# A change to a kernel

A Trainium2 kernel in raw Bass. Each change is traced through the code before it is run; then its result is given, and at the end why.

## The inputs

From the reference program:

~~~python
D_MODEL = 1024
BATCH = 1
SEQ = 256
DEPTH = 1
N_META = 16
CONV_DIM = 512
CONV_WIDTH = 31
N_HEADS = 8
QK_NOPE_DIM = 64
QK_ROPE_DIM = 32
QK_HEAD_DIM = QK_NOPE_DIM + QK_ROPE_DIM
V_HEAD_DIM = 64
Q_LORA_RANK = 256
KV_LORA_RANK = 128
ROPE_THETA = 10000.0
Q_BLOCK = 128
N_BRANCHES = 2
N_EXPERTS = 32
TOP_K = 4
D_FF = 1024
SWIGLU_LIMIT = 7.0
SWIGLU_ALPHA = 1.702
MOE_BLOCK = 256
NORM_EPS = 1e-6
NEG_INF = -1e30
COLS_CONV = 2 * CONV_DIM
COLS_Q = Q_LORA_RANK
COLS_KV = KV_LORA_RANK + QK_ROPE_DIM
COLS_GATE = N_BRANCHES * D_MODEL
IN_COLS = COLS_CONV + COLS_Q + COLS_KV + COLS_GATE
SPLITS = (COLS_CONV, COLS_CONV + COLS_Q, COLS_CONV + COLS_Q + COLS_KV)
kernel_name = 'hybrid_meta_conv_mla_moe_layer'
_drawn_inputs = setup_inputs
def setup_inputs(seed: int = 0) -> dict:
    key = jax.random.key(seed)
    ks = jax.random.split(key, 32)
    f32 = jnp.float32
    def w(k, shape, fan_in):
        return jax.random.normal(k, shape, f32) * (fan_in ** -0.5)
    def gain(k, shape):
        return 1.0 + 0.02 * jax.random.normal(k, shape, f32)
    def bias(k, shape, s=0.02):
        return s * jax.random.normal(k, shape, f32)
    Dp = DEPTH
    return {
        'x': jax.random.normal(ks[0], (BATCH, SEQ, D_MODEL), f32),
        'meta_tokens': jax.random.normal(ks[1], (N_META, D_MODEL), f32),
        'attn_norm_w': gain(ks[2], (Dp, D_MODEL)),
        'w_in': w(ks[3], (Dp, D_MODEL, IN_COLS), D_MODEL),
        'conv_dw_w': w(ks[4], (Dp, CONV_WIDTH, CONV_DIM), CONV_WIDTH),
        'conv_dw_b': bias(ks[5], (Dp, CONV_DIM)),
        'conv_ln_w': gain(ks[6], (Dp, CONV_DIM)),
        'conv_ln_b': bias(ks[7], (Dp, CONV_DIM)),
        'conv_pw2_w': w(ks[8], (Dp, CONV_DIM, D_MODEL), CONV_DIM),
        'q_a_norm_w': gain(ks[9], (Dp, Q_LORA_RANK)),
        'w_q_b': w(ks[10], (Dp, Q_LORA_RANK, N_HEADS * QK_HEAD_DIM), Q_LORA_RANK),
        'kv_a_norm_w': gain(ks[11], (Dp, KV_LORA_RANK)),
        'w_kv_b': w(ks[12], (Dp, KV_LORA_RANK, N_HEADS * (QK_NOPE_DIM + V_HEAD_DIM)), KV_LORA_RANK),
        'q_norm_w': gain(ks[13], (Dp, QK_HEAD_DIM)),
        'k_norm_w': gain(ks[14], (Dp, QK_HEAD_DIM)),
        'w_o_mla': w(ks[15], (Dp, N_HEADS * V_HEAD_DIM, D_MODEL), N_HEADS * V_HEAD_DIM),
        'gate_b': bias(ks[16], (Dp, COLS_GATE)),
        'w_out': w(ks[17], (Dp, D_MODEL, D_MODEL), D_MODEL),
        'ffn_norm_w': gain(ks[18], (Dp, D_MODEL)),
        'router_w': w(ks[19], (Dp, D_MODEL, N_EXPERTS), D_MODEL),
        'router_b': bias(ks[20], (Dp, N_EXPERTS), 0.01),
        'w_gate_up': w(ks[21], (Dp, N_EXPERTS, D_MODEL, 2 * D_FF), D_MODEL),
        'b_gate_up': bias(ks[22], (Dp, N_EXPERTS, 2 * D_FF)),
        'w_down': w(ks[23], (Dp, N_EXPERTS, D_FF, D_MODEL), D_FF),
        'b_down': bias(ks[24], (Dp, N_EXPERTS, D_MODEL)),
    }
def setup_inputs(seed=0):
    import zlib
    import numpy as np
    out = dict(_drawn_inputs(seed))
    spreads = {}
    factors = {'kv_a_norm_w': 3.008,
     'q_norm_w': 4.393,
     'k_norm_w': 3.296,
     'gate_b': 3.162,
     'b_gate_up': 5.309,
     'b_down': 6.093}
    for name, (base, spread) in spreads.items():
        noise = np.random.default_rng([zlib.crc32(name.encode()), seed]).standard_normal(out[name].shape)
        drawn = base * np.exp(spread * noise) if base else spread * noise
        out[name] = __import__('jax').numpy.asarray(drawn.astype(out[name].dtype))
    for name, factor in factors.items():
        out[name] = (out[name] * factor).astype(out[name].dtype)
    return out
~~~

## The kernel

This version passes the check below. Parts that the changes do not touch are left out, as marked.

~~~python
from contextlib import ExitStack
import numpy as np
import concourse.bass as bass
from concourse import mybir
F32 = mybir.dt.float32
BF16 = mybir.dt.bfloat16
I32 = mybir.dt.int32
U32 = mybir.dt.uint32
ALU = mybir.AluOpType
ACT = mybir.ActivationFunctionType
AX_X = mybir.AxisListType.X
P = 128
D = 1024
KD = D // P
SEQ = 256
# ... lines 16 to 18 left out
CT = CONV // P
TAPS = 31
PAD = TAPS - 1 - META
H = 8
# ... lines 23 to 29 left out
E = 32
# ... lines 31 to 34 left out
EXTRA = SEQ * TOPK // SLOTS
GC, GR = 4, 2
DC, DR = 2, 4
PER, RING10 = GC + DC, 10
ROUND = 5
SIDE = [0, 1, 0, 1, 2]
# ... lines 41 to 44 left out
C_ID, C_ONE, C_TRI, C_MASK, C_IOTA, C_RK, C_RQ, C_SEL, C_END = 0, 128, 256, 384, 656, 913, 1009, 1073, 1107
C_ODD = 1105
R_ATTN, R_DWB, R_LNW, R_LNB, R_QA, R_KVA, R_GB, R_FFN, R_END = 0, 8, 12, 16, 20, 22, 23, 39, 47
# ... lines 48 to 68 left out
def bank_plan():
# ... lines 70 to 73 left out
    add("pa", 0, "pa_ready", 1)
# ... lines 75 to 78 left out
    add("par", 5, "par_ready", 1)
# ... lines 80 to 114 left out
def gate_up_piece(n, c):
    if n == E - 1:
        return PER * n - 1 + c
    return PER * n - 2 + c if n else c
def down_piece(n, h):
    if n == E - 1:
        return PER * n + 4 + h
    if n == E - 2:
        return PER * n + 4 + 5 * h
    return PER * n + 8 + h
ORDER = {gate_up_piece(n, c): (n, c) for n in range(E) for c in range(GC)}
ORDER.update({down_piece(n, h): (n, GC + h) for n in range(E) for h in range(DC)})
EARLY = {RING10: [1, 2, None], **{RING10 + i: [2 + i, None] for i in range(1, 2 * GC)}}
EARLY_WORDS = {k: [0, 1024, 2048, 4096] if k == RING10 else [0, 2048, 4096] for k in EARLY}
ALONE = [gate_up_piece(3, 3)]
# ... lines 130 to 136 stand in the diff
        slot, paired = k % RING10, in_pairs(*piece_number(k))
        if not (paired and slot % 2) and k not in ALONE:
            counts[slot] += 16
        table[k] = counts[slot]
        if paired and slot % 2:
            table[k - 1, "pair"] = counts[slot - 1]
    return table, counts
def piece_use(n, h):
    return down_piece(n, h) + 1
def layer(nc, a, out):
    plan, turns = bank_plan()
    ctx = ExitStack()
    with ctx:
        named = {}
        def sem(name):
            named[name] = ctx.enter_context(nc.semaphore(name))
            return named[name]
        GU, DN, W = 16384, 8192, 12248
        arena = ctx.enter_context(nc.sbuf_tensor("arena", [P, 2 * GU + DN + W], F32))
        psum = ctx.enter_context(nc.psum_tensor("psum", [P, 8, 512], F32))
# ... lines 157 to 164 left out
        pair_gu = [grid(slot_at[i], 2 * GR, 2 * FF) for i in range(0, RING10, 2)]
        pair_dn = [grid(slot_at[i], 2 * DR, D) for i in range(0, RING10, 2)]
        slot_dn = [grid(at, DR, D) for at in slot_at]
        RING = 6
        win = [grid(A0 + CHUNK + 2048 * s, KD, 256) for s in range(RING)]
        at = A0
        hnT = grid(at, KD, L); at += KD * L
        qnT = grid(at, 2, SEQ); at += 2 * SEQ
        ckvn = words(at, L); at += L
        sqq = grid(at, 2, SEQ); at += 2 * SEQ
# ... lines 175 to 177 left out
        wo = grid(D0, 4, D)
        pw2 = grid(D0 + 4096, 4, D)
        xpos = grid(B0, 3, D)
        junk = words(B0 + 3072, D)
        head_sq = [words(B0, 3 * H * HD), words(B0 + 3 * H * HD, 2 * H * HD)]
        gT = grid(B0, 16, SEQ)
        hc = grid(B0 + 4096, CT, PAD + L)
        sqc = grid(B0 + 4096, CT, SEQ)
        half_mix = grid(B0 + 5248, 2, SEQ)
        lnsum = grid(B0 + 5760, 2, SEQ)
        rsb = words(B0 + 6272, L)
        rsb2 = words(B0 + 6272 + L, SEQ)
        at = B0 + 8192
# ... lines 191 to 198 left out
        at = W0 + C_END
        par = words(at, R_END); at += R_END
        dw = words(at, TAPS * CT); at += TAPS * CT
        small = words(at, 384); at += 384
        WB = at
# ... lines 204 to 219 left out
        mixT = grid(WB + 1024, KD, SEQ)
        h1 = grid(WB + 3072, 2, D)
        at = WB + 5248
        at += D
        bias_gu = words(at, FF).bitcast(BF16); at += FF
        ov_s = words(at, 320)
        rwt = grid(at, KD, E); at += KD * E
# ... lines 227 to 232 left out
        pick = [words(at + 32 * i, 32).bitcast(BF16) for i in range(ROUND - 1)] + [words(WB + 5184, 32).bitcast(BF16)]; at += 128
        xe = [grid(at, KD, SLOTS), grid(WB + 5504, KD, SLOTS), grid(at + 512, KD, SLOTS)]; at += 1024
        sT = [grid(at, 2, P), grid(WB + 6016, 2, P), grid(at + 256, 2, P)]; at += 512
        fnw = words(at, KD); at += KD
# ... lines 237 to 239 left out
        bias_dn = [words(W0 + C_MASK, 256).bitcast(BF16), tk[:, 128:384].bitcast(BF16)]
        PARTS = 3 * E
        staged = words(slot_at[3], 3 * D)
        xn3 = words(WB, 3072).bitcast(BF16).rearrange("p (t s d) -> p t s d", t=2, s=3)
        remains = xe[0].rearrange("p k s -> p (k s)").rearrange("p (b n) -> p b n", b=2)
        at = WB + 3072
        g_s = words(at, 512); at += 512
        aT = grid(at, 4, P); at += 512
        a_s = words(at, 512); at += 512
        y_s = words(at, 512); at += 512
        sg = y_s
        ysb = grid(slot_at[2], 4, 512)
        x_end = words(slot_at[3], D)
# ... lines 253 to 269 left out
        bank_full = [sem(f"bank_full{b}") for b in range(8)]
        dve_step, act_step, pool_step = sem("dve_step"), sem("act_step"), sem("pool_step")
        in_ident, in_const, in_attn, in_rows, in_cols = (sem(n) for n in ("in_ident", "in_const", "in_attn", "in_rows", "in_cols"))
        in_x = [sem(f"in_x{t}") for t in range(3)]
        in_win = [sem(f"in_win{s}") for s in range(RING)]
        in_wqb, in_wkvb, in_wo, in_pw2 = sem("in_wqb"), sem("in_wkvb"), sem("in_wo"), sem("in_pw2")
        in_norm = sem("in_norm")
        in_wout, in_res, in_router, in_bias = sem("in_wout"), sem("in_res"), sem("in_router"), sem("in_bias")
# ... lines 278 to 283 stand in the diff
                     "kraw_ready qraw_ready ksq_ready qsq_ready khvar_ready khroot_ready qhvar_ready qhroot_ready k_ready q_ready "
                     "kT_ready qT_ready max_ready exp_ready prob_ready probT_ready gT_ready gates_ready oT_ready conv_step "
                     "lnsum_ready lncent_ready lnsq_ready lnvar_ready lnroot_ready lny_ready silu_ready ymix_ready mix_ready "
                     "h1_ready ssq_ready rest_ready h1root_ready hT_ready hT_last "
# ... lines 288 to 294 stand in the diff
        TR = [P, P, META]
        def places(t):
            first = META + t * P if t < 2 else 0
            return slice(first, first + TR[t])
        pieces = ["kv", "q"] + [("c", j) for j in range(CT)] + [("g", j) for j in range(8)]
# ... lines 300 to 302 left out
        piece_at = {name: (i % RING, 16 * sum(len(win_parts[pieces[k]]) for k in range(i % RING, i + 1, RING)))
                    for i, name in enumerate(pieces)}
# ... lines 305 to 315 left out
        def _(sp):
# ... lines 317 to 319 left out
            def load_win(i):
                slot, name = i % RING, pieces[i]
                if i >= RING:
                    sp.wait_ge(*piece_used[pieces[i - RING]])
                src = w_in.rearrange("(k p) c -> p k c", p=P)
                for to, frm, n in win_parts[name]:
                    sp.dma_start(win[slot][:, :, to:to + n], src[:, :, frm:frm + n]).then_inc(in_win[slot], 16)
# ... lines 327 to 344 left out
            for i in range(10, len(pieces)):
                load_win(i)
            def load(e, piece, slot, words=None, landed=None):
                w = weights_gu if piece < GC else weights_dn
                src = w[e:e + 1] if isinstance(e, int) else w[bass.ds(e, 1)]
                if piece < GC:
                    if isinstance(e, int) and e == 0:
                        src = src[:, piece * GR * P:(piece + 1) * GR * P, :].rearrange("a (j p) f -> p (a j) f", j=GR)
                    else:
                        src = src[:, piece // 2 * 4 * P:(piece // 2 + 1) * 4 * P, :].rearrange(
                            "a (p j) f -> p (a j) f", j=4)[:, piece % 2 * GR:(piece % 2 + 1) * GR, :]
                else:
                    h = piece - GC
                    src = src.rearrange("a (p j) f -> p (a j) f", j=2 * DR)[:, h * DR:(h + 1) * DR, :]
                to = slot_gu[slot] if piece < GC else slot_dn[slot]
                if words:
                    width = 2 * FF if piece < GC else D
                    rows_in = slice(words[0] // width, -(-words[1] // width))
                    cols_in = slice(words[0] % width, (words[1] - 1) % width + 1)
                    to, src = to[:, rows_in, cols_in], src[:, rows_in, cols_in]
                sp.dma_start(to, src).then_inc(landed or in_slot[slot], 16)
            def load_early(k):
                for i, value in enumerate(EARLY[k]):
                    if value:
                        sp.wait_ge(S.part_used, value)
                    else:
                        sp.wait_ge(S.used, k - RING10 + 1)
                    load(*piece_number(k), k % RING10, EARLY_WORDS[k][i:i + 2], in_early[k] if value else None)
            def load_pair(e, piece, slot):
                w = weights_gu if piece < GC else weights_dn
                src = w[e:e + 1] if isinstance(e, int) else w[bass.ds(e, 1)]
                if piece < GC:
                    src = src[:, piece // 2 * 4 * P:(piece // 2 + 1) * 4 * P, :].rearrange("a (p j) f -> p (a j) f", j=4)
                else:
                    src = src.rearrange("a (p j) f -> p (a j) f", j=2 * DR)
                to = pair_gu if piece < GC else pair_dn
                sp.dma_start(to[slot // 2], src).then_inc(in_slot[slot], 16)
            def load_last():
                src = weights_dn[E - 1].rearrange("(p j) f -> p j f", j=2 * DR)[:, DR:2 * DR, :]
                slot = (E * PER - 1) % RING10
                for j in range(DR):
                    sp.dma_start(slot_dn[slot][:, j, :], src[:, j, :]).then_inc(in_last[j], 16)
            def load_piece(k):
                load(*piece_number(k), k % RING10)
# ... lines 389 to 415 left out
            def next_pieces(ks, used=0, expert=0):
                for k in ks:
                    e, piece = piece_number(k)
                    paired = in_pairs(e, piece)
                    if k in EARLY:
                        load_early(k)
                        continue
# ... lines 423 to 429 stand in the diff
                    else:
                        load_last()
            period, turns = ROUND * PER, (E - 2) // ROUND
            next_pieces(range(RING10, RING10 + period))
            with sp.Fori(0, turns - 2) as it:
                next_pieces(range(RING10 + period, RING10 + 2 * period), period * it, ROUND * it)
            next_pieces(range(RING10 + period * (turns - 1), PER * E))
            sp.wait_ge(S.used, piece_use(E - 3, DC - 1))
            sp.dma_start(x_end, x[0:P, :]).then_inc(in_end, 16)
            sp.wait_ge(S.overflow_ready, 1)
            count = sp.value_load(ovni[0:1, :], min_val=0, max_val=EXTRA)
            with sp.If(count > 0):
                with sp.Fori(0, count) as j:
                    e = sp.value_load(ove[0:1, bass.ds(j, 1)], min_val=0, max_val=E - 1)
# ... lines 444 to 453 stand in the diff
            nc.gpsimd.memset(small, 1.0).then_inc(S.cols_clear, 1)
            pool.wait_ge(S.cols_clear, 1)
            nc.gpsimd.memset(eps, EPS).then_inc(S.cols_clear, 1)
            nc.gpsimd.memset(idle, 0.0).then_inc(S.cols_clear, 1)
# ... lines 458 to 475 left out
            parts = [(bias_gu, 0, 2 * FF), (bias_dn[0], 2 * FF, 512), (bias_dn[1], 2 * FF + 512, 512)]
            done = 0
            for level in range(3):
                rows_in = slice(0, E * (3 - level))
# ... lines 480 to 492 left out
        def _(pe):
            mm = nc.tensor.matmul
            def fill(job):
# ... lines 496 to 499 left out
                return psum[:, bank, :]
            def filled(job, ins):
                ins.then_inc(bank_full[plan[job][0]], 1)
            def busy(bank, times, n):
# ... lines 504 to 514 stand in the diff
                pe.wait_ge(S.xs_ready, i + 1)
                b = fill(job)
                for k in range(4 if t < 2 else 8):
                    kt = 4 * c + k
                    last = nc.tensor.transpose(b[:, r * k:r * (k + 1)], xpos[0:r, t, kt * P:(kt + 1) * P],
                                               ident[0:r, 0:r])
                filled(job, last)
            def project(b, piece, c0, m, n0, n):
                slot, value = piece_at[piece]
                pe.wait_ge(in_win[slot], value)
                for k in range(KD):
                    last = mm(b, win[slot][:, k, c0:c0 + m], hnT[:, k, n0:n0 + n], start=(k == 0),
                              stop=(k == KD - 1))
# ... lines 528 to 535 left out
            for k in range(KD):
                g = k % 4
                last = mm(b[ROPE * g:ROPE * (g + 1), 0:L], win[piece_at["kv"][0]][:, k, P:P + ROPE], hnT[:, k, :],
# ... lines 539 to 541 left out
            b = fill("par")
            nc.tensor.transpose(b[:, 0:R_END], rows[0:R_END, 0, :], ident[0:R_END, 0:R_END])
            filled("par", nc.tensor.transpose(b[:, 128:128 + TAPS * CT], rows[0:TAPS * CT, 1, :],
                                              ident[0:TAPS * CT, 0:TAPS * CT]))
            b = fill("q")
            for j in range(2):
                last = project(b[:, j * SEQ:(j + 1) * SEQ], "q", P * j, P, META, SEQ)
# ... lines 549 to 555 left out
            filled("ssk", mm(fill("ssk")[:, 0:L], ones, sqk, start=True, stop=True))
            pe.wait_ge(S.squares, 2)
            b = fill("ssq")[:, 0:SEQ]
            for j in range(2):
                last = mm(b, ones, sqq[:, j, :], start=(j == 0), stop=(j == 1))
# ... lines 561 to 564 left out
            for t in range(3):
                for c in range(2):
                    rows_of = ckvn[:, places(t)] if t < 2 else ckvn4
                    filled(("kvb", t, c), mm(fill(("kvb", t, c)), rows_of, wkvb[:, c * 512:(c + 1) * 512], start=True,
# ... lines 569 to 607 left out
            def gate_tile(s, first, last):
                b = fill(("gate", s)) if first == 0 else psum[:, plan["gate", s][0], :]
                slot, value = piece_at["g", s // 2]
                pe.wait_ge(in_win[slot], value)
# ... lines 612 to 620 left out
            def values(p):
# ... lines 622 to 628 left out
                for i in range(2):
                    mm(y[i][:, P:SEQ], v[:, 1, vh[i]], turned[i][:, 2 * P:3 * P], start=False, stop=False,
                       skip_group_check=True)
# ... lines 632 to 673 left out
            def total(t, c):
                return psum[:, 2 * t + c, :]
# ... lines 676 to 684 left out
            def turn_state(part):
                t, c, n = part
                pe.wait_ge(S.h1_ready, OUT_PARTS.index(part) + 1)
# ... lines 688 to 703 left out
            def residual(t, c, first, last):
                mm(total(t, c)[:, first:last], ident, h1[:, t, c * 512 + first:c * 512 + last], start=(first == 0), stop=False,
                   skip_group_check=True)
# ... lines 707 to 721 left out
            filled(("rank", 0), mm(small_bank[:, RANK + E:RANK + 2 * E], ones, maskt[:, 0, :], start=False, stop=False,
                                   skip_group_check=True))
# ... lines 724 to 744 left out
            filled(("rank", 1), mm(small_bank[:, RANK + E:RANK + 2 * E], tri, maskt[:, 1, :], start=False, stop=True,
                                   skip_group_check=True))
            residual(1, 1, 0, 512)
            filled(("xe", 0), gather_first(1, 0, GR))
            gather_first(1, GR, KD).then_inc(S.gathered, 1)
# ... lines 750 to 752 left out
            G, U, X, Y = (psum[:, bank, :] for bank in range(4, 8))
            def gather(n, i):
                pe.wait_ge(S.built, n + 1)
                pe.wait_ge(S.split_ready, 2 * GC)
                pe.wait_ge(S.sT_ready, n)
                for k in range(KD):
                    for t in range(2):
                        for part in range(3):
                            last = mm(X[:, k * SLOTS:(k + 1) * SLOTS], xn3[:, t, part, k * P:(k + 1) * P],
                                      ph[i][:, t, :], start=(t == 0 and part == 0), stop=(t == 1 and part == 2))
# ... lines 763 to 769 left out
            def channels(y, half):
                return y.rearrange("p (q h r) -> p h q r", h=DC, r=DR)[:, half]
            def biases(n, p, first):
# ... lines 773 to 776 left out
                for half in range(2):
                    for o, b in ((0, G), (1, U)):
                        last = mm(b[64 * half:64 * half + 64, :], pick[p][0:PARTS, :],
                                  channels(bias_gu[0:PARTS, o * FF:(o + 1) * FF], half), start=first, stop=not first)
                return last
            def gate_up_part(i, c, piece, first=False, last_stops=True, parts=()):
                slot, loads, early = piece
                pe.wait_ge(in_slot[slot], loads)
                if early:
                    pe.wait_ge(*early)
                for j in range(GR):
                    k = GR * c + j
                    for o, b in ((0, G), (FF, U)):
                        for half in range(2):
                            last = mm(b[64 * half:64 * half + 64, :], xe[i][:, k, :],
                                      channels(slot_gu[slot][:, j, o:o + FF], half),
                                      start=(k == 0 and first), stop=(k == KD - 1 and last_stops))
# ... lines 794 to 796 left out
            def gate_up(n, i, pieces, parts=()):
                pe.wait_ge(S.xe_ready, n + 1)
                for c in range(GC):
                    gate_up_part(i, c, pieces[c], parts=parts).then_inc(S.used, 1)
            def turn_act(n, b=Y):
                pe.wait_ge(S.act_ready, n + 1)
                cols_of = a_s.rearrange("p (q j) -> p j q", j=DR)
                for j in range(DR):
                    last = nc.tensor.transpose(b[:, j * P:(j + 1) * P], cols_of[:, j, :], ident)
                last.then_inc(S.aT_done, 1)
# ... lines 807 to 826 stand in the diff
                                      stop=(h == DC - 1 and j == DR - 1))
                    last.then_inc(S.used, 1)
            def scatter(n, i):
                pe.wait_ge(S.y_ready, n + 1)
                for t in range(2):
                    for c in range(2):
# ... lines 833 to 838 stand in the diff
                early = (in_early[k], 16 * len(EARLY.get(k, [0, 0])) - 16) if k in in_early else None
                return k % RING10, loaded[k] + per_turn[k % RING10] * turn, early
            def gu_of(n, turn=0):
                return [landed(gate_up_piece(n, c), turn) for c in range(GC)]
            def dn_of(n, turn=0):
                return [landed(down_piece(n, h), turn) for h in range(DC)]
            free(4)
            free(5)
            first = SIDE[-1]
            for c in range(GC):
                if c == 2:
                    residual(1, 0, 0, 512)
                    b = fill("cnt")[:, 0:E]
                    mm(b, ones, maskt[:, 0, :], start=True, stop=False)
                    filled("cnt", mm(b, ones, maskt[:, 1, :], start=False, stop=True))
                pe.wait_ge(*((S.xe_half, 1) if c == 0 else (S.xe_ready, 1)))
                if c == GC - 1:
# ... lines 856 to 858 left out
                if c == GC - 1:
                    pe.wait_ge(S.built, 1)
                    pe.wait_ge(S.bias_step, BIAS_STEPS)
                    last = biases(0, ROUND - 1, False)
                last.then_inc(S.used, 1)
            gather(1, SIDE[0])
            biases(1, 0, True)
            def expert(n, u, gu, dn):
                after = SIDE[(u + 1) % ROUND]
                gate_up(n, SIDE[u], gu, [(0, FF)] if u == 0 else [])
                turn(n, SIDE[u])
                turn_act(n - 1)
                gather(n + 1, after)
                down(n - 1, (u - 1) % ROUND, dn)
                biases(n + 1, (u + 1) % ROUND, True)
                scatter(n - 1, SIDE[u - 1])
            rounds = (E - 2) // ROUND
            with pe.Fori(0, rounds - 1) as it:
                for u in range(ROUND):
                    expert(ROUND * it + (1 + u), u, gu_of(1 + u, it), dn_of(u, it))
            for u in range(ROUND):
                n = ROUND * (rounds - 1) + 1 + u
                expert(n, u, gu_of(n), dn_of(n - 1))
            turn_act(E - 2)
            down(E - 2, ROUND - 1, dn_of(E - 2), halves=[0])
            pe.wait_ge(S.xe_ready, E)
            for c in range(GC):
# ... lines 886 to 898 stand in the diff
                with pe.Fori(0, count) as j:
                    n = j + E
                    gather(n, 0)
                    turn(n, 0)
                    pieces = [(GC + k, all_loads[GC + k] + 16 + 16 * j, None) for k in range(PER)]
                    biases(n, 0, True)
# ... lines 905 to 911 stand in the diff
            def full(job):
                bank, turn, _ = plan[job]
                act.wait_ge(bank_full[bank], turn + 1)
                return psum[:, bank, :]
            spare = [0]
# ... lines 917 to 919 left out
            act.dma_start(rows[R_ATTN:R_ATTN + KD, 0, :], a["attn_norm_w"][0].rearrange("(r c) -> r c", c=P)
# ... lines 921 to 924 left out
            for i, t in enumerate((2, 0, 1)):
# ... lines 926 to 932 left out
                f(rsx[:, t:t + 1], ssx[:, t:t + 1], ACT.Sqrt, scale=1.0 / D, bias=eps).then_inc(S.xroot_ready, 1)
            act.wait_ge(S.pa_ready, 1)
            _, t, c = HN_ACT
            b = full(HN_ACT).rearrange("p (k j) -> p k j", k=4)
            for k in range(4):
                last = f(hnT[:, 4 * c + k, places(t)], b[:, k, :], ACT.Copy,
                         scale=par[:, R_ATTN + 4 * c + k:R_ATTN + 4 * c + k + 1])
            last.then_inc(S.hn_act, 1)
            b = full("ckv")
            nc.scalar.copy(ckvn, b[:, 0:L])
            f(sqk, b[:, 0:L], ACT.Square).then_inc(S.squares, 1)
            nc.scalar.copy(kpeT, full("kpe")[:, 0:L]).then_inc(S.kpe_ready, 1)
            b = full("par")
            nc.scalar.copy(par[:, R_DWB:R_END], b[:, R_DWB:R_END])
            nc.scalar.copy(dw, b[:, 128:128 + TAPS * CT]).then_inc(S.par_ready, 1)
            b = full("q").rearrange("p (j n) -> p j n", j=2)
            nc.scalar.copy(qnT, b)
            f(sqq, b, ACT.Square).then_inc(S.squares, 1)
            def conv_gate(j):
                if j >= 2:
                    act.wait_ge(S.convin_ready, j - 1)
                f(sig[:, j % 2, :], full(("cg", j))[:, 0:L], ACT.Sigmoid).then_inc(S.csig_ready, 1)
# ... lines 955 to 961 left out
            for t in range(3):
                for c in range(2):
                    b = full(("kvb", t, c)).rearrange("p (h d) -> p h d", h=4)
                    kv_heads = kk[0:TR[t], t, :].rearrange("p (h d) -> p h d", h=H)[:, 4 * c:4 * c + 4, :]
                    v_heads = v[:, t, :].rearrange("p (h d) -> p h d", h=H)[:, 4 * c:4 * c + 4, :]
                    nc.scalar.copy(kv_heads[:, :, 0:NOPE], b[0:TR[t], :, 0:NOPE])
                    if t == 2:
                        nc.scalar.copy(v_heads[0:64, 0::2, :], b[0:64, 0::2, NOPE:NOPE + VD])
                        nc.scalar.copy(v_heads[64:P, 1::2, :], b[64:P, 1::2, NOPE:NOPE + VD]).then_inc(S.v_ready, 1)
                    else:
                        nc.scalar.copy(v_heads, b[:, :, NOPE:NOPE + VD]).then_inc(S.v_ready, 1)
# ... lines 973 to 1000 left out
            def heads_out(j):
                nc.scalar.copy(oT[:, j, :], full(("ot", j))[:, 0:SEQ]).then_inc(S.oT_ready, 1)
# ... lines 1003 to 1005 left out
            for s in range(2 * H):
# ... lines 1007 to 1015 left out
                if t == 0:
                    nc.scalar.copy(turned[:, 0:P], b[:, 0:P]).then_inc(S.probT_ready, 1)
# ... lines 1018 to 1037 left out
            def square_sum(part):
                t, c, n = OUT_PARTS[part]
                act.wait_ge(S.h1_ready, part + 1)
                f(squares[:, 0:n], h1[:, t, c:c + n], ACT.Square, accum_out=ssq[:, part:part + 1]).then_inc(S.ssq_ready, 1)
            def turned_in(part):
                t, c, n = OUT_PARTS[part]
                b = full(("ht",) + OUT_PARTS[part])[:, 0:n]
                nc.scalar.copy(hT[:, c // P:(c + n) // P, :], b.rearrange("p (k n) -> p k n", n=P)).then_inc(S.hT_ready, 1)
            def root(t, part):
                act.wait_ge(S.ssq_ready, part + 1)
# ... lines 1048 to 1057 left out
            full(("lg", 0))
# ... lines 1059 to 1068 left out
            def high_part(m):
                t, c = m // GC, m % GC
# ... lines 1071 to 1073 left out
            def middle_part(m):
                t, c = m // GC, m % GC
                act.wait_ge(S.remains_ready, m + 1)
                nc.scalar.copy(xn3[:, t, 1, 256 * c:256 * (c + 1)], remains[:, m % 2, :]).then_inc(S.mid_ready, 1)
# ... lines 1078 to 1080 left out
            for m in range(2 * GC):
                middle_part(m)
                if m + 2 < 2 * GC:
                    high_part(m + 2)
            X, Y = psum[:, 6, :], psum[:, 7, :]
            def turned_out(n, i):
                act.wait_ge(S.turned, n + 1)
                nc.scalar.copy(sT[i], X[:, 0:2 * P].rearrange("p (t s) -> p t s", t=2)).then_inc(S.sT_ready, 1)
# ... lines 1089 to 1091 left out
            def act_out(n, b=Y):
                act.wait_ge(S.aT_done, n + 1)
                nc.scalar.copy(aT, b.rearrange("p (c s) -> p c s", c=4)).then_inc(S.aT_ready, 1)
            def result_out(n, last_act=None, b=Y):
                if last_act is not None:
                    act.wait_ge(S.act_ready, last_act + 1)
                nc.scalar.copy(y_s, b).then_inc(S.y_ready, 1)
            turned_out(0, SIDE[-1])
            sigmoid(0)
            with act.Fori(0, (E - 2) // ROUND) as it:
                for u in range(ROUND):
                    n = ROUND * it + (1 + u)
                    turned_out(n, SIDE[u])
                    sigmoid(n)
                    act_out(n - 1)
                    act.wait_ge(S.used, PER * n + 4)
                    result_out(n - 1, n)
            act_out(E - 2)
            turned_out(E - 1, SIDE[0])
            sigmoid(E - 1)
# ... lines 1112 to 1119 stand in the diff
                with act.Fori(0, count) as j:
                    n = j + E
                    turned_out(n, 0)
                    sigmoid(n)
# ... lines 1124 to 1131 stand in the diff
            tt, ts, stt = nc.vector.tensor_tensor, nc.vector.tensor_scalar, nc.vector.scalar_tensor_tensor
            def link(ins):
                chain[0] += 1
                ins.then_inc(dve_step, 1)
                dve.wait_ge(dve_step, chain[0])
            def full(job):
                bank, turn, _ = plan[job]
                dve.wait_ge(bank_full[bank], turn + 1)
                return psum[:, bank, :]
            def scaled(i, t):
# ... lines 1142 to 1144 left out
                for c in range(parts):
                    part = xpos[0:r, t, c * D // parts:(c + 1) * D // parts]
                    ts(part, part, rsx[0:r, t:t + 1], None, ALU.mult).then_inc(S.xs_ready, 1)
            def turned_in(job):
                _, t, c = job
                n, r = 4 if t < 2 else 8, TR[t]
                b = full(job)[:, 0:n * r].rearrange("p (k j) -> p k j", k=n)
                w = par[:, R_ATTN + 4 * c:R_ATTN + 4 * c + n].unsqueeze(2).to_broadcast([P, n, r])
                tt(hnT[:, 4 * c:4 * c + n, places(t)], b, w, ALU.mult).then_inc(S.hn_ready, 1)
            dve.wait_ge(S.cols_clear, 3)
# ... lines 1155 to 1163 stand in the diff
            scaled(2, 1)
            for job in HN_DVE[2:]:
                turned_in(job)
            dve.wait_ge(S.par_ready, 1)
            def conv_in(j):
                b = full(("ca", j))
                dve.wait_ge(S.csig_ready, j + 1)
                tt(hc[:, j, PAD:], b[:, 0:L], sig[:, j % 2, :], ALU.mult).then_inc(S.convin_ready, 1)
            taps = [(2 * pair + i, k) for pair in range(CT // 2) for k in range(TAPS) for i in range(2)]
            tap = iter(enumerate(taps))
            def conv_taps(n):
                for _ in range(n):
# ... lines 1176 to 1179 left out
                    if k == 0:
                        dve.wait_ge(S.convin_ready, j + 1)
                        ins = ts(acc[:, j, :], hc[:, j, 0:SEQ], w, par[:, R_DWB + j:R_DWB + j + 1], ALU.mult, ALU.add)
                    else:
                        dve.wait_ge(S.conv_step, at - 1)
                        ins = stt(acc[:, j, :], hc[:, j, k:k + SEQ], w, acc[:, j, :], ALU.mult, ALU.add)
# ... lines 1186 to 1188 left out
            ts(rsb, full("ssk")[:, 0:L], 1.0 / KVL, EPS, ALU.mult, ALU.add).then_inc(S.lvar_ready, 1)
            ts(rsb2, full("ssq")[:, 0:SEQ], 1.0 / QL, EPS, ALU.mult, ALU.add).then_inc(S.lvar_ready, 1)
            dve.wait_ge(S.lroot_ready, 1)
            link(nc.vector.reciprocal(rsb, rsb))
            link(stt(ckvn, ckvn, par[:, R_KVA:R_KVA + 1], rsb, ALU.mult, ALU.mult))
# ... lines 1194 to 1197 left out
            for j in range(2):
                last = stt(qnT[:, j, :], qnT[:, j, :], par[:, R_QA + j:R_QA + j + 1], rsb2, ALU.mult, ALU.mult)
# ... lines 1200 to 1205 left out
            def rotary(y, tiles, nr, rope, sq_ready):
# ... lines 1207 to 1209 left out
                link(tt(weighted.rearrange("p (g d) -> p g d", d=ROPE), heads[:, :, NOPE:HD],
# ... lines 1211 to 1216 left out
                part = [tmp[:, (2 + i) * n * half:(3 + i) * n * half].rearrange("p (t h d) -> p t h d", t=tiles, h=H)
                        for i in range(4)]
                tt(part[0], w4[:, :, :, 0:half], cos, ALU.mult)
                tt(part[1], w4[:, :, :, half:ROPE], sin, ALU.mult)
                tt(part[2], w4[:, :, :, half:ROPE], cos, ALU.mult)
# ... lines 1222 to 1235 left out
            tt(k_heads, k_heads, hs.unsqueeze(2).to_broadcast([P, 3 * H, HD]), ALU.mult).then_inc(S.k_ready, 1)
# ... lines 1237 to 1267 left out
            def channel_sum(y):
                link(tt(lnsum, y[:, 0:2, :], y[:, 2:4, :], ALU.add))
                tt(lnsum[:, 0, :], lnsum[:, 0, :], lnsum[:, 1, :], ALU.add).then_inc(S.lnsum_ready, 1)
# ... lines 1271 to 1283 left out
            ts(rsb2, full("lnvar")[:, 0:SEQ], 1.0 / CONV, EPS, ALU.mult, ALU.add).then_inc(S.lnvar_ready, 1)
            dve.wait_ge(S.lnroot_ready, 1)
            link(nc.vector.reciprocal(rsb2, rsb2))
            tt(acc, acc, rsb2.unsqueeze(1).to_broadcast([P, CT, SEQ]), ALU.mult).then_inc(S.lny_ready, 1)
# ... lines 1288 to 1306 left out
            def out_part(i):
                t, c, n = OUT_PARTS[i]
                y = h1[:, t, c:c + n]
                tt(y, full(("ho",) + OUT_PARTS[i])[:, 0:n], y, ALU.add).then_inc(S.h1_ready, 1)
            def rest_of(to, part, add):
                dve.wait_ge(S.ssq_ready, part + 1)
# ... lines 1313 to 1346 left out
            def build_rest(e, i, p, base):
# ... lines 1348 to 1352 left out
                nc.vector.tensor_copy(pick[p], sel[:, col].to_broadcast([P, SLOTS])).then_inc(S.built, 1)
# ... lines 1354 to 1357 left out
            G, U, X = psum[:, 4, :], psum[:, 5, :], psum[:, 6, :]
# ... lines 1359 to 1363 left out
            def rows_of(n, i):
                dve.wait_ge(S.gathered, n + 1)
                rows_out(i, 0, KD).then_inc(S.xe_ready, 1)
            def activations(n, used, after=None, first=False):
                dve.wait_ge(S.used, used)
                ts(g_s, G, LIMIT, None, ALU.min).then_inc(S.g_ready, 1)
                if not first:
                    dve.wait_ge(S.aT_done, n)
                ts(a_s, U, LIMIT, -LIMIT, ALU.min, ALU.max).then_inc(S.a_step, 1)
# ... lines 1373 to 1379 left out
                tt(a_s, a_s, sg, ALU.mult).then_inc(S.act_ready, 1)
# ... lines 1381 to 1396 left out
            nc.vector.tensor_copy(hT[:, 7, :], full(("ht",) + OUT_PARTS[4])[:, 0:P]).then_inc(S.hT_last, 1)
# ... lines 1398 to 1404 left out
            rows_out(first, 0, GR, natural, full(("xe", 0))).then_inc(S.xe_half, 1)
            dve.wait_ge(S.gathered, 1)
            rows_out(first, GR, KD, natural).then_inc(S.xe_ready, 1)
# ... lines 1408 to 1410 left out
            build(1, SIDE[0], 0, 0)
            def remains_of(m):
                t, c = m // GC, m % GC
# ... lines 1414 to 1420 left out
            def low_part(m):
                t, c = m // GC, m % GC
                dve.wait_ge(S.mid_ready, m + 1)
                tt(xn3[:, t, 2, 256 * c:256 * (c + 1)], remains[:, m % 2, :], xn3[:, t, 1, 256 * c:256 * (c + 1)],
                   ALU.subtract).then_inc(S.split_ready, 1)
            remains_of(0)
            for m in range(2 * GC):
                if m + 1 < 2 * GC:
                    remains_of(m + 1)
                low_part(m)
            nc.vector.tensor_copy(counts, full("cnt")[:, 0:E]).then_inc(S.cnt_ready, 1)
            activations(0, GC, SIDE[0], first=True)
# ... lines 1433 to 1439 left out
            tt(code, valid, iota[:, 0:96], ALU.mult)
# ... lines 1441 to 1446 left out
            link(tt(turns1, turns1, turns2, ALU.add))
# ... lines 1448 to 1452 left out
            with dve.Fori(0, (E - 2) // ROUND) as it:
                for u in range(ROUND):
                    after = SIDE[(u + 1) % ROUND]
                    build(ROUND * it + (2 + u), after, (u + 1) % ROUND, 0)
                    n = ROUND * it + (1 + u)
                    activations(n, PER * n + 2, after)
            activations(E - 1, PER * (E - 1) + 3)
            dve.wait_ge(S.overflow_ready, 1)
            count = dve.value_load(ovni[0:1, :], min_val=0, max_val=EXTRA)
            with dve.If(count > 0):
                with dve.Fori(0, count) as j:
                    e = dve.value_load(ove[0:1, bass.ds(j, 1)], min_val=0, max_val=E - 1)
                    base = dve.value_load(ovb[0:1, bass.ds(j, 1)], min_val=0, max_val=256 - SLOTS + 1)
                    dve.wait_ge(S.used, PER * j + PER * E)
                    build(e, 0, 0, base)
# ... lines 1468 to 1479 stand in the diff
def kernel(**inputs):
    import concourse.bacc as bacc
    from concourse.bass_utils import run_bass_kernel_spmd
    nc = bacc.Bacc("TRN2", target_bir_lowering=False, num_devices=1)
# ... lines 1484 to 1487 left out
    out = nc.dram_tensor("out_y", (1, SEQ, D), F32, kind="ExternalOutput").ap()
# ... lines 1489 to 1491 left out
~~~

## The check

Each version is built for the chip and then run in the instruction-level simulator with its race detector on. The run must end, and the outputs must be finite and agree with the reference within bounds. A version can fail by a data race, a semaphore race, a deadlock, NaN or inf, wrong values, a read of memory that it has not written, or a refusal by the build. The simulator fills memory that was never written with NaN and refuses most reads of bytes that still belong to an earlier tile. The race detector takes semaphore waits and drains, with what follows from them, as order. Queue order serves between TensorE's matmuls and transposes, except in the row-tile case below; on another engine it does not order a compute instruction's write after an earlier compute instruction's read, whatever the distance. It also counts as data races, when nothing orders them, two engines on one PSUM bank and 32-partition quadrant, reads included; two matmuls from different row tiles of one tiling mode into one bank and quadrant; and two Pool instructions in which different Q7 cores both read or both write the same 16 partitions, the cores being counted from each operand's start partition. A wait on an engine's compute instruction covers its earlier compute instructions. Most reads of SBUF or PSUM bytes last written under another tensor's name are refused, padding included.

## Change 1, to the kernel above

~~~diff
--- before.py
+++ after.py
@@ -130,7 +130,7 @@
 def piece_number(k):
     return ORDER[k]
 def in_pairs(n, c):
-    return n > 2 and (n > 3 or c >= GC) and n < E - 2
+    return n > 2 and (n > 3 or c >= GC) and n < (E - 2 if c < GC else E - 3)
 def loads_of():
     counts, table = [0] * RING10, {}
     for k in range(PER * E):
@@ -278,6 +278,7 @@
         in_slot = [sem(f"in_slot{i}") for i in range(RING10)]
         in_end = sem("in_end")
         in_last = [sem(f"in_last{j}") for j in range(DR)]
+        in_late = sem("in_late")
         in_early = {k: sem(f"in_early{k}") for k in list(EARLY) + ALONE}
         for name in ("cols_clear pads_clear zero_clear pa_ready par_ready hn_act meta_ready xss_ready xroot_ready xs_ready hn_ready "
                      "squares kpe_ready lvar_ready lroot_ready lat_ready csig_ready convin_ready v_ready "
@@ -288,7 +289,7 @@
                      "router_ready logits_ready bound_ready exp_done mask_ready rank_ready place_ready "
                      "hi_ready remains_ready mid_ready split_ready cnt_ready gate_ready overflow_ready bias_step used built gathered "
                      "part_used xe_half xe_ready turned sT_ready g_ready a_step sg_ready act_ready aT_done aT_ready y_ready scattered0 scattered "
-                     "fin_act fin_dve stored").split():
+                     "down_half pair_done fin_act fin_dve stored").split():
             sem(name)
         S = type("Semaphores", (), named)
         block = ctx.enter_context(nc.Block())
@@ -423,7 +424,10 @@
                     if paired and piece % 2:
                         continue
                     sp.wait_ge(S.used, used + (k + paired - RING10 + 1))
-                    if paired:
+                    if k == down_piece(E - 2, 1):
+                        load(e, piece, k % RING10, (0, 2 * D))
+                        load(e, piece, k % RING10, (2 * D, 4 * D), in_late)
+                    elif paired:
                         load_pair(expert + e, piece, k % RING10)
                     elif k < PER * E - 1:
                         load(expert + e, piece, k % RING10, landed=in_early[k] if k in ALONE else None)
@@ -444,10 +448,11 @@
                     sp.wait_ge(S.used, PER * j + PER * E)
                     for piece in range(PER):
                         load(e, piece, GC + piece)
-            for i in range(4):
-                sp.wait_ge(*((S.fin_act, 1) if i == 2 else (S.fin_dve, min(i + 1, 3))))
-                sp.dma_start(out[0, (i // 2) * P:(i // 2 + 1) * P, (i % 2) * 512:(i % 2 + 1) * 512], ysb[:, i, :]
-                             ).then_inc(S.stored, 16)
+            for part in range(2):
+                for t in range(2):
+                    sp.wait_ge(S.fin_act if t else S.fin_dve, part + 1)
+                    sp.dma_start(out[0, t * P:(t + 1) * P, part * 512:(part + 1) * 512], ysb[:, 2 * t + part, :]
+                                 ).then_inc(S.stored, 16)
             sp.wait_ge(S.stored, 64)
         @block.gpsimd
         def _(pool):
@@ -504,11 +509,10 @@
                 for _ in range(times):
                     mm(psum[:, bank, 0:n], idle[:, 0:P], idle[:, 0:n], start=True, stop=True)
             pe.wait_ge(S.cols_clear, 3)
-            busy(6, 3, SEQ)
+            busy(6, 4, SEQ)
             pe.wait_ge(in_ident, 16)
             pe.wait_ge(in_attn, 16)
             filled("pa", nc.tensor.transpose(fill("pa")[:, 0:KD], rows[R_ATTN:R_ATTN + KD, 0, :], ident[0:KD, 0:KD]))
-            busy(6, 2, SEQ)
             for i, job in enumerate(HN):
                 _, t, c = job
                 r = TR[t]
@@ -807,20 +811,18 @@
             def down_bias(p, b=Y):
                 for c in range(2):
                     mm(b[64 * c:64 * c + 64, :], pick[p][0:PARTS, :], bias_dn[c][0:PARTS, :], start=True, stop=False)
-            def down(n, p, pieces, halves=range(DC), b=Y, in_pieces=False):
+            def down(n, p, pieces, halves=range(DC), b=Y, late=False):
                 if 0 in halves:
                     pe.wait_ge(S.aT_ready, n + 1)
-                    if not in_pieces:
-                        down_bias(p)
+                    down_bias(p)
                 for h in halves:
                     slot, loads, early = pieces[h]
-                    if h == 0 or not in_pieces:
-                        pe.wait_ge(in_slot[slot], loads)
+                    pe.wait_ge(in_slot[slot], loads)
                     if early:
                         pe.wait_ge(*early)
                     for j in range(DR):
-                        if h and in_pieces:
-                            pe.wait_ge(in_last[j], 16)
+                        if late and j == DR // 2:
+                            pe.wait_ge(in_late, 16)
                         for c in range(2):
                             last = mm(b[64 * c:64 * c + 64, :], aT[:, j, 64 * h:64 * h + 64],
                                       slot_dn[slot][:, j, c * 512:(c + 1) * 512], start=False,
@@ -833,6 +835,58 @@
                         last = mm(total(t, c), sT[i][64 * c:64 * c + 64, t, :], y_s[64 * c:64 * c + 64, :],
                                   start=False, stop=False, skip_group_check=True)
                     last.then_inc(S.scattered if t else S.scattered0, 1)
+            def scatter_more(n, i):
+                pe.wait_ge(S.y_ready, n + 2)
+                for c in range(2):
+                    for t in range(2):
+                        last = mm(total(t, c), sT[i][64 * c:64 * c + 64, t, :], y_s[64 * c:64 * c + 64, :],
+                                  start=False, stop=False, skip_group_check=True)
+                    last.then_inc(S.scattered if c else S.scattered0, 1)
+            def last_columns(y):
+                return y.rearrange("p (b c n) -> p c b n", b=2, c=2)
+            last_y = [G[:, 0:256], U[:, 0:256]]
+            def last_bias():
+                for part in range(2):
+                    for c in range(2):
+                        mm(last_y[part][64 * c:64 * c + 64, :], pick[0][0:PARTS, :],
+                           bias_dn[part][0:PARTS, 256 * c:256 * c + 256], start=True, stop=False)
+            def last_scatter(part, crossed):
+                if crossed:
+                    pe.wait_ge(S.pair_done, 2 * part + 2)
+                for t in range(2):
+                    c = 1 - t if crossed else t
+                    last = mm(total(t, part)[:, 256 * c:256 * c + 256], sT[SIDE[0]][64 * c:64 * c + 64, t, :],
+                              y_s[64 * c:64 * c + 64, 256 * part:256 * part + 256], start=False, stop=False,
+                              skip_group_check=True)
+                    if not crossed:
+                        last.then_inc(S.pair_done, 1)
+                return last
+            def last_down(pieces):
+                pe.wait_ge(S.aT_ready, E)
+                pe.wait_ge(in_slot[pieces[0][0]], pieces[0][1])
+                for j in range(DR):
+                    w = last_columns(slot_dn[pieces[0][0]][:, j, :])
+                    for part in range(2):
+                        for c in range(2):
+                            last = mm(last_y[part][64 * c:64 * c + 64, :], aT[:, j, 0:64], w[:, c, part], start=False,
+                                      stop=False)
+                last.then_inc(S.used, 1)
+                for part in range(2):
+                    for j in range(DR):
+                        if part == 0:
+                            pe.wait_ge(in_last[j], 16)
+                        w = last_columns(slot_dn[pieces[1][0]][:, j, :])
+                        for c in range(2):
+                            last = mm(last_y[part][64 * c:64 * c + 64, :], aT[:, j, 64:128], w[:, c, part],
+                                      start=False, stop=(j == DR - 1))
+                        if part and j == DR - 2:
+                            pe.wait_ge(S.y_ready, E)
+                            last_scatter(0, False)
+                    last.then_inc(S.used if part else S.down_half, 1)
+                last_scatter(0, True).then_inc(S.scattered0, 1)
+                pe.wait_ge(S.y_ready, E + 1)
+                last_scatter(1, False)
+                last_scatter(1, True).then_inc(S.scattered, 1)
             loaded, all_loads = loads_of()
             per_turn = [48, 0] * (RING10 // 2)
             def landed(k, turn=0):
@@ -886,13 +940,12 @@
                 gate_up_part(SIDE[0], c, gu_of(E - 1)[c]).then_inc(S.used, 1)
                 if c == 1:
                     turn(E - 1, SIDE[0])
-            down(E - 2, ROUND - 1, dn_of(E - 2), halves=[1])
+            down(E - 2, ROUND - 1, dn_of(E - 2), halves=[1], late=True)
             pe.wait_ge(S.sT_ready, E)
             turn_act(E - 1, X)
-            down_bias(0, G)
+            last_bias()
             scatter(E - 2, SIDE[-1])
-            down(E - 1, 0, dn_of(E - 1), b=G, in_pieces=True)
-            scatter(E - 1, SIDE[0])
+            last_down(dn_of(E - 1))
             pe.wait_ge(S.overflow_ready, 1)
             count = pe.value_load(ovni[0:1, :], min_val=0, max_val=EXTRA)
             with pe.If(count > 0):
@@ -905,7 +958,7 @@
                     gate_up(n, 0, pieces[0:GC])
                     turn_act(n)
                     down(n, 0, pieces[GC:PER])
-                    scatter(n, 0)
+                    scatter_more(n, 0)
         @block.scalar
         def _(act):
             f = nc.scalar.activation
@@ -1112,8 +1165,10 @@
             act.wait_ge(S.used, PER * E - 2)
             result_out(E - 2, E - 1)
             act_out(E - 1, X)
-            act.wait_ge(S.used, PER * E)
-            result_out(E - 1, b=psum[:, 4, :])
+            for part in range(2):
+                act.wait_ge(*((S.used, PER * E) if part else (S.down_half, 1)))
+                at = slice(256 * part, 256 * part + 256)
+                nc.scalar.copy(y_s[:, at], psum[:, 4 + part, 0:256]).then_inc(S.y_ready, 1)
             act.wait_ge(S.overflow_ready, 1)
             count = act.value_load(ovni[0:1, :], min_val=0, max_val=EXTRA)
             with act.If(count > 0):
@@ -1124,8 +1179,9 @@
                     act_out(n)
                     act.wait_ge(S.used, PER * n + PER)
                     result_out(n)
-            act.wait_ge(S.scattered, count + E)
-            nc.scalar.copy(ysb[:, 2, :], psum[:, 2, :]).then_inc(S.fin_act, 1)
+            for part in range(2):
+                act.wait_ge(S.scattered if part else S.scattered0, count + E)
+                nc.scalar.copy(ysb[:, 2 + part, :], psum[:, 2 + part, :]).then_inc(S.fin_act, 1)
         @block.vector
         def _(dve):
             chain = [0]
@@ -1155,9 +1211,9 @@
             dve.wait_ge(in_x[2], 16)
             nc.vector.tensor_tensor_reduce(meta_sq[0:META, :], xpos[0:META, 2, :], xpos[0:META, 2, :], 1.0, 0.0, ALU.mult,
                                            ALU.add, ssx[0:META, 2:3]).then_inc(S.meta_ready, 1)
-            nc.vector.tensor_copy(par[:, R_ATTN:R_ATTN + KD], full("pa")[:, 0:KD]).then_inc(S.pa_ready, 1)
             scaled(0, 2)
             scaled(1, 0)
+            nc.vector.tensor_copy(par[:, R_ATTN:R_ATTN + KD], full("pa")[:, 0:KD]).then_inc(S.pa_ready, 1)
             dve.wait_ge(S.pa_ready, 1)
             turned_in(HN_DVE[0])
             turned_in(HN_DVE[1])
@@ -1468,12 +1524,10 @@
                     dve.wait_ge(S.gathered, j + E + 1)
                     rows_out(0, 0, KD).then_inc(S.xe_ready, 1)
                     activations(j + E, PER * j + PER * E + GC)
-            dve.wait_ge(S.scattered0, count + E)
             dve.wait_ge(in_end, 16)
-            for i in range(2):
-                tt(ysb[:, i, :], psum[:, i, :], x_end[:, 512 * i:512 * (i + 1)], ALU.add).then_inc(S.fin_dve, 1)
-            dve.wait_ge(S.scattered, count + E)
-            nc.vector.tensor_copy(ysb[:, 3, :], psum[:, 3, :]).then_inc(S.fin_dve, 1)
+            for part in range(2):
+                dve.wait_ge(S.scattered if part else S.scattered0, count + E)
+                tt(ysb[:, part, :], psum[:, part, :], x_end[:, 512 * part:512 * (part + 1)], ALU.add).then_inc(S.fin_dve, 1)
 _INS = ["x", "meta_tokens", "attn_norm_w", "w_in", "conv_dw_w", "conv_dw_b", "conv_ln_w", "conv_ln_b", "conv_pw2_w",
         "q_a_norm_w", "w_q_b", "kv_a_norm_w", "w_kv_b", "q_norm_w", "k_norm_w", "w_o_mla", "gate_b", "w_out",
         "ffn_norm_w", "router_w", "router_b", "w_gate_up", "b_gate_up", "w_down", "b_down"]
~~~

### Trace

1. The hunks in order.
- `in_pairs`: the down pieces of expert 29 (E-3) are no longer paired; touches `loads_of`, `in_slot[2]`, `in_slot[3]`.
- New semaphores `in_late`, `down_half`, `pair_done`.
- `next_pieces`: piece `down_piece(30,1)` loads as two halves, the second on `in_late`.
- Stores: order part/t, waits on `fin_dve` and `fin_act` at 1, 2.
- `busy(6, 4, SEQ)`, the second `busy` removed; bank 6.
- `down`: `in_pieces` replaced by `late`.
- New `scatter_more`, `last_bias`, `last_scatter`, `last_down`; banks 0-3, 4, 5; `y_s`, `bias_dn`.
- PE tail and overflow loop call them.
- ACT: two half copies into `y_s`; final copies of banks 2, 3.
- DVE: the `par` copy moves after `scaled(1, 0)`; final adds of banks 0, 1.

2. Piece numbers: down(29) = 182, 183 (slots 2, 3); gate_up(31) = 185..188; down(30) = 184, 189 (slots 4, 9); down(31) = 190, 191 (slots 0, 1). Unpaired, 182 waits `used` >= 173 and 183 waits >= 174, each adding 16 to its own slot; `loads_of` counts from the same `in_pairs`. The loops with `per_turn` stop short of them: SP's loop covers pieces 40..159, PE's loop n = 1..25, and n = 30 uses `dn_of(29)` with turn 0. The load layout `(p j)` sliced by `h` equals the pair layout. Slot 3 last carried piece 173 as part of a pair, released by `used` 174. Counts agree.

3. Piece 189: words (0, 2048) with width 1024 give rows 0:2 and columns 0:1024; (2048, 4096) gives rows 2:4. The first adds 16 to `in_slot[9]`, as the table expects; `late and j == DR // 2` waits `in_late` 16 before row 2. In the overflow path slot 9 is reloaded after `used` >= 192, and `all_loads[9]` is unchanged. Closed.

4. `used` still reaches 192: `last_down` adds one after the first half (191) and one at `part` 1 (192). `S.down_half` gets one increment and one wait.

5. Is bank 4 or 5 still read when `last_bias` writes? `turn_act(E - 1, X)` waits `act_ready` >= 32, the last DVE step of `activations(31)`, which follows the reads of G and U and, through `sg`, the sigmoid. That wait covers them. Each `start=True` matmul covers one bank and 64 partitions, separate quadrants per `c`, so no group clears another.

6. Columns. `last_columns` gives column b·512 + c·256 + n, so `w[:, c, part]` is 512·part + 256·c. `bias_dn[part][:, 256c:256c+256]` is the same range. `last_scatter` writes `total(t, part)[:, 256c:...]` from `y_s[64c:64c+64, 256·part:...]` with `sT[...][64c:64c+64, t]`. Uncrossed gives (t, c) = (0,0), (1,1); crossed gives (0,1), (1,0). All four blocks are covered once per part.

7. Row tiles. `sT[64c:...]` places c = 0 and c = 1 in different row tiles, which queue order does not order within one bank. `scatter(30)` writes bank 0 (rows 0), bank 1 (rows 64), bank 2 (rows 0), bank 3 (rows 64). `last_scatter(0, False)` writes bank 0 from rows 0 and bank 2 from rows 64: bank 2 changes row tile against `scatter(30)`. Does a wait lie between? It is preceded by `pe.wait_ge(S.y_ready, E)`. `y_ready` 31 is `result_out(30)`; 32 is ACT's part-0 copy, which waits `down_half`, raised by a PE matmul issued after `scatter(30)`. That covers `scatter(30)`. `last_scatter(0, True)` waits `pair_done` >= 2, both uncrossed matmuls. `last_scatter(1, False)` writes bank 1 from rows 0 and bank 3 from rows 64 after `y_ready` 33, which follows `used` 192, again after `scatter(30)`. The crossed pair waits `pair_done` >= 4. In overflow, `scatter_more` waits `y_ready` n+2 = 34 for j = 0, which follows that trip's `down` and so every earlier scatter. All switches are guarded.

8. `y_s` writes by ACT. The part-0 copy must follow `scatter(30)`'s reads: `down_half` covers them; `used` 192 covers them for part 1. `sg = y_s` was last read by DVE at `act_ready` 32, which `result_out(E - 2, E - 1)` waited on. ACT reads bank 4 while PE writes bank 5 for part 1 and banks 0, 2: no shared bank. ACT reads bank 5 after `used` 192, its last write.

9. Overflow trip j = 0: does `sigmoid(32)` overwrite `y_s` while `last_scatter(1, ...)` reads it? ACT first runs `turned_out(32)`, waiting `turned` 33 from a PE `turn` issued after `last_down`; the wait covers it. Does `biases(32, 0, True)` write banks 4, 5 under ACT's copies? PE has already waited `y_ready` 33, the second copy. Closed by that line.

10. Final counts. `scattered0`: experts 0..30 give 31, `last_scatter(0, True)` gives 32, each overflow trip one more, so `count + E` is the last increment; likewise `scattered`. The last `scattered0` increment sits after banks 0 and 2 are finished in both paths (`c` = 0 in `scatter_more` writes `total(0,0)`, `total(1,0)`). DVE reads bank 0 and ACT bank 2 while PE writes banks 1, 3; then DVE bank 1, ACT bank 3. The engines stay on separate banks. Increments all come from PE matmuls, which the Trainium skill ("TensorE: Matmul & The Clock Gate") states complete in program order.

11. `ysb` lies in slot 2, last read by `down(29)` (piece 182), long before `scattered0` 32; overflow loads use slots 4..9. `x_end` in slot 3 waits `used` >= 184, and PE's `down(29)` waited for piece 183's DMA before that. Stores: `ysb[:, 2t+part]` waits `fin_dve` part+1 for t = 0 and `fin_act` part+1 for t = 1, matching the writers. Four stores give `stored` 64.

12. The moved `par` copy. `full("pa")` reads bank 0; PE's first HN transpose waits `xs_ready` 1, and a later `fill` of bank 0 waits `pa_ready` through the plan. DVE's `scaled(0, 2)` and `scaled(1, 0)` wait on ACT's roots, raised before `act.wait_ge(S.pa_ready, 1)`. If PE stalls on `pa_ready`, DVE's copy needs only `bank_full[0]` 1, already raised: no cycle. The bank assignment of HN jobs and the body of `scaled` are left out. The removed `busy` carried no waits in its printed lines.

13. Weighing. No step found an unordered access, a wrong count or a cycle. The riskiest new access is `last_scatter(0, False)` writing bank 2 from rows 64 after `scatter(30)` wrote it from rows 0, closed by `pe.wait_ge(S.y_ready, E)` through `down_half`, and the crossed pairs closed by `pair_done`. The forecast is a pass, with a data race the likeliest alternative.

Verdict before the run: it passes the check (chance of passing: 80 in 100).

### Result

The version passed the check. It also gave the right result on a Trainium2 chip.

## Why change 1 passed

A near version failed with a data race:

~~~text
PsumBankConflict: PSUM bank conflict (core 0): PE WRITE(psum) and the earlier PE WRITE(psum) both use PSUM bank 0, partitions 0-31, and nothing orders them: the earlier instruction is PE instruction #4101 and engine PE is only synchronized with PE instructions through #4094. PSUM collision: two Tensor Engine matmuls from different row tiles (stationary operands at SBUF partitions 0 and 64, tiling mode 64x128) write the same PSUM bank quadrant (partitions 0-127 and 0-127) without ordering. The PE array runs different row tiles of one tiling mode concurrently; on trn2 this is NRT error 1004 (PSUM_COLLISION) at 4 or more fp32 columns per matmul and silently wrong sums at 1-2 columns.
[cut]
~~~

From that version to this one:

~~~diff
--- before.py
+++ after.py
@@ -290,5 +290,5 @@
                      "hi_ready remains_ready mid_ready split_ready cnt_ready gate_ready overflow_ready bias_step used built gathered "
                      "part_used xe_half xe_ready turned sT_ready g_ready a_step sg_ready act_ready aT_done aT_ready y_ready scattered0 scattered "
-                     "down_half fin_act fin_dve stored").split():
+                     "down_half pair_done fin_act fin_dve stored").split():
             sem(name)
         S = type("Semaphores", (), named)
@@ -851,9 +851,14 @@
                         mm(last_y[part][64 * c:64 * c + 64, :], pick[0][0:PARTS, :],
                            bias_dn[part][0:PARTS, 256 * c:256 * c + 256], start=True, stop=False)
-            def last_scatter(part, pairs):
-                for t, c in pairs:
+            def last_scatter(part, crossed):
+                if crossed:
+                    pe.wait_ge(S.pair_done, 2 * part + 2)
+                for t in range(2):
+                    c = 1 - t if crossed else t
                     last = mm(total(t, part)[:, 256 * c:256 * c + 256], sT[SIDE[0]][64 * c:64 * c + 64, t, :],
                               y_s[64 * c:64 * c + 64, 256 * part:256 * part + 256], start=False, stop=False,
                               skip_group_check=True)
+                    if not crossed:
+                        last.then_inc(S.pair_done, 1)
                 return last
             def last_down(pieces):
@@ -877,9 +882,10 @@
                         if part and j == DR - 2:
                             pe.wait_ge(S.y_ready, E)
-                            last_scatter(0, [(0, 0), (1, 1)])
+                            last_scatter(0, False)
                     last.then_inc(S.used if part else S.down_half, 1)
-                last_scatter(0, [(0, 1), (1, 0)]).then_inc(S.scattered0, 1)
+                last_scatter(0, True).then_inc(S.scattered0, 1)
                 pe.wait_ge(S.y_ready, E + 1)
-                last_scatter(1, [(0, 0), (1, 1), (0, 1), (1, 0)]).then_inc(S.scattered, 1)
+                last_scatter(1, False)
+                last_scatter(1, True).then_inc(S.scattered, 1)
             loaded, all_loads = loads_of()
             per_turn = [48, 0] * (RING10 // 2)
~~~

The most fragile place is `last_scatter`, where one `total` bank is now written from two row tiles. `total(0, 0)` (bank 0) gets columns 0:256 from `sT[...][0:64]` and columns 256:512 from `sT[...][64:128]`. In the earlier `scatter`, each bank `2 * t + c` was written only from the row tile of its own `c`, so queue order was enough.

The rule comes from the Trainium skill ("PSUM — Partial Sum Buffer"): different row tiles must not write one bank and quadrant at once, and software has to order them. The message agrees.

The line that keeps it right is `pe.wait_ge(S.pair_done, 2 * part + 2)`. Each uncrossed matmul raises `pair_done`, so the crossed pair waits for 2, then 4.

The near version issued `last_scatter(0, [(0, 1), (1, 0)])` with no such wait and got a conflict on bank 0 between matmuls with stationary operands at partitions 0 and 64. The pair is likely `(0, 0)` and `(0, 1)`. If #4094 is the `down_half` matmul, known through `y_ready`, then six part-1 matmuls follow it and `(0, 0)` is the seventh, which matches #4101. Its four-pair call for part 1 has the same gap on banks 1 and 3, which the message does not show.

The trace in hindsight. The forecast was right. Step 7 decided it: it listed bank and row tile for `scatter(30)` and the uncrossed pairs and closed the crossed pairs with `pair_done` 2 and 4, the wait the near version lacked. Step 13 ranked the bank 2 switch above that pair.

Step 8 is false in "ACT reads bank 4 while PE writes ... banks 0, 2": those writes wait `y_ready` 32, which that copy raises, so only bank 5 overlaps it.

Steps 5 and 9 rested on the left-out `sigmoid` and part of `activations`, and step 12 on the left-out bank plan and `scaled`. The pass settles step 12's doubt about the moved `par` copy. No run shows whether the overflow loop was entered.

To carry over. When a change makes matmuls with stationary operands at different start partitions write one PSUM bank, even at disjoint columns, list bank and row tile for each matmul. Then find a wait or an explicit drain at every switch of row tile within one tiling mode, bank and quadrant, because queue order does not cover it.
